# A change to a kernel

A Trainium2 kernel in raw Bass. Each change is traced through the code before it is run; then its result is given, and at the end why.

## The inputs

From the reference program:

~~~python
D_MODEL = 1024
BATCH = 1
SEQ = 256
DEPTH = 1
ATT_HEADS = 8
ATT_KV_HEADS = 2
ATT_HEAD_DIM = 64
ATT_GROUP = ATT_HEADS // ATT_KV_HEADS
WINDOW = 128
ATT_BLOCK = 128
RET_HEADS = 4
RET_KEY_DIM = 128
RET_VAL_DIM = 256
RET_CHUNK = 128
D_FF = -(-8 * D_MODEL // (3 * 256)) * 256
EPS = 1e-6
ATT_Q_W = ATT_HEADS * ATT_HEAD_DIM
ATT_KV_W = ATT_KV_HEADS * ATT_HEAD_DIM
RET_QK_W = RET_HEADS * RET_KEY_DIM
RET_V_W = RET_HEADS * RET_VAL_DIM
IN_WIDTHS = (ATT_Q_W, ATT_KV_W, ATT_KV_W, RET_QK_W, RET_QK_W, RET_V_W, RET_V_W, D_MODEL, D_MODEL)
D_IN = sum(IN_WIDTHS)
CHUNK = 64
MIX_A_WIDTH = D_MODEL // 2
MIX_B_WIDTH = D_MODEL - MIX_A_WIDTH
A_GROUPS = 8
A_GROUP_DIM = MIX_A_WIDTH // A_GROUPS
A_BLOCK = 128
B_HEADS = 8
B_HEAD_DIM = MIX_B_WIDTH // B_HEADS
B_LEFT_CHUNKS = 8
B_BAND = (B_LEFT_CHUNKS + 1) * CHUNK
REL_CLIP = 128
PEER_HEADS = 8
PEER_NKEYS = 128
PEER_EXPERTS = PEER_NKEYS * PEER_NKEYS
PEER_QDIM = 256
PEER_HALF = PEER_QDIM // 2
PEER_TOPK = 16
def setup_inputs(seed=0):
    out = dict(first_inputs(seed))
    for name, value in second_inputs(seed + 1).items():
        if name != "x":
            out[name + "_2"] = value
    return out
def setup_inputs(seed=0):
    import zlib
    import numpy as np
    out = dict(_drawn_inputs(seed))
    spreads = {}
    factors = {'norm_mix': 3.041,
     'att_sinks': 9.862,
     'ret_gn_gain': 6.869,
     'norm_ffn': 3.694,
     'ln_mix_g_2': 3.991,
     'gmlp_norm_g_2': 20.04,
     'q_norm_g_2': 8.0,
     'k_norm_g_2': 8.0,
     'rel_bias_2': 22.477,
     'ln_ffn_g_2': 64.0,
     'gmlp_b_s_2': 3.485}
    for name, (base, spread) in spreads.items():
        noise = np.random.default_rng([zlib.crc32(name.encode()), seed]).standard_normal(out[name].shape)
        drawn = base * np.exp(spread * noise) if base else spread * noise
        out[name] = __import__('jax').numpy.asarray(drawn.astype(out[name].dtype))
    for name, factor in factors.items():
        out[name] = (out[name] * factor).astype(out[name].dtype)
    return out
~~~

## The kernel

This version passes the check below. Parts that the changes do not touch are left out, as marked.

~~~python
import math
from contextlib import ExitStack
import concourse.bass as bass
from concourse import mybir
def two_block_kernel(
    nc, x, x_t, w_in, att_sinks, w_att_o, w_ret_o, w_out, norm_ffn, w_gate, w_up, w_down,
    final_norm, seam_cols, w_in_2, gmlp_norm_g_2, gmlp_ws_t, rel_bias_2,
    w_out_2, ln_ffn_g_2, peer_w_query_2, peer_keys_t, peer_uv, out,
):
    f32, f32r, u32 = mybir.dt.float32, mybir.dt.float32r, mybir.dt.uint32
    ALU, ACT, AX = mybir.AluOpType, mybir.ActivationFunctionType, mybir.AxisListType
    ds = bass.ds
    P = 128
    S, D = x.shape[1], x.shape[2]
    TB = S // P
    KD = D // P
    EPS = 1e-6
    MASKED = -1e30
    HEADS, KV_HEADS, HD = 8, 2, 64
    GROUP = HEADS // KV_HEADS
    RH, RK, RV = 4, 128, 256
    FF = w_gate.shape[2]
    IN2 = w_in_2.shape[2]
    HALF = D // 2
    NKEYS, TOPK, PEER_HEADS = 128, 16, 8
    HP = 2 * PEER_HEADS
    REL = rel_bias_2.shape[2]
    CHUNK = 512
    AQ, AK, AV, RQ, RKO, RVO = 0, 512, 640, 768, 1280, 1792
    RG, GA, GR = 2816, 3840, 4864
    IN1 = w_in.shape[2]
    slopes = [2.0 ** (-8.0 * (h + 1) / HEADS) for h in range(HEADS)]
    log_decay = [math.log(1.0 - 2.0 ** (-5.0 - h)) for h in range(RH)]
    RET_SCALE = RK ** -0.5
    HD_SCALE = HD ** -0.5
    C_IN, C_ATT, C_RET, C_OUT, C_FF, C_DOWN, C_IN2, C_OUT2, C_QUERY, C_END = 0, 12, 14, 16, 18, 29, 40, 45, 47, 51
    N_FF = FF // 256
    assert N_FF == C_DOWN - C_FF == C_IN2 - C_DOWN
    def numbered(*groups):
        at, first = 0, {}
        for name, count in groups:
            first[name] = at
            at += count
        return first
    TR = numbered(("q_att", 2), ("k_att", 1), ("ret_qk", 4), ("p_att", 6),
                  ("ret", 4), ("merged", 4), ("norm2", 4), ("ff", 11), ("norm3", 4),
                  ("qk_band", 4), ("p_0", 2), ("p_1a", 2), ("mixed_00", 1), ("p_1b", 2), ("norm4_00", 1), ("mixed_01", 1),
# ... lines 48 to 54 stand in the diff
                  ("s_1", 2), ("s_2", 2), ("s_3", 2))
    RS = numbered(("norm1", 1), ("ret", 1), ("norm2", 2), ("final", 2), ("band", 1), ("gate", 1), ("norm4", 2))
    NORM = numbered(("norm2", 1), ("norm3", 1), ("norm4", 1))
    HEAD_Q = CHUNK // 2
    M_SECOND = C_OUT2 + 1
    RIGHT_FILLED, LEFT_FILLED = C_OUT2 + 1, C_OUT2 + 2
    FILLED_FIRST, FILLED_SECOND = C_OUT2 + 3, C_OUT2 + 4
    FREED_OUT2 = [(C_OUT2 + 1) // 2 + 1, C_OUT2 // 2 + 1]
    FREED_SECOND = [FREED_OUT2[1] + 2, FREED_OUT2[1] + 1]
    SCORE_JOBS = [(0, 0, 4), (0, 4, 4), (1, 0, 2), (1, 4, 2), (1, 2, 2), (1, 6, 2)]
    PAIRS = HEADS // 2
    FIRST_HEADS, LAST_HEADS = (0, 1, 4, 5), (2, 3, 6, 7)
    PROBS_AT = {(b, h0 + h): 4 * n + h * (b + 1) for n, (b, h0, hn) in enumerate(SCORE_JOBS) for h in range(hn)}
    G_RET, G_BS, G_Q, G_K, G_MIX, G_COLS = 0, 8, 16, 17, 18, 32
    SC_MIX, SC_AQ, SC_FFN, SC_FINAL, SC_IN2, SC_PEER, SC_COLS = 0, 2, 4, 6, 8, 10, 12
    SCALES = numbered(("norm1", 1), ("norm2", 2), ("final", 1), ("norm4", 2))
    RING = 8
    ROWS = PEER_HEADS * TOPK
    APART = TOPK - 2
    WARM = 11
    ctx = ExitStack()
    with ctx:
        def sb(name, shape, dt=f32):
            return ctx.enter_context(nc.sbuf_tensor(name, shape, dt))
        def sem(name):
            return ctx.enter_context(nc.semaphore(name))
        RAW, BIG, ARENA = 4 * 2048, TB * IN1 + 512, 12288
        AT_RAW = 0
        AT_BIG = AT_RAW + RAW
        AT_ARENA = AT_BIG + BIG
        AT_SPARE = AT_ARENA + ARENA
# ... lines 86 to 162 left out
        bn = sb("bn", [P, TB * RH, 6])
        mv = sb("mv", [P, TB * RH, 2])
        T = AT_BIG + 8192
        tk_work = at("tk_work", T, [P, 2 * P])
        tk_rest = at("tk_rest", T + 256, [P, 2 * P])
        cand = at("cand", T + 512, [P, TOPK * TOPK])
        cand_rest = at("cand_rest", T + 768, [P, TOPK * TOPK])
        hit = at("hit", T + 1024, [P, TOPK, TOPK])
        expert = [at(f"expert{i}", T + 1280 + TOPK * i, [P, TOPK], u32) for i in range(2)]
        diag = [at(f"diag{i}", T + 1536 + 128 * i, [P, P]) for i in range(4)]
        tk_top = sb("tk_top", [P, 2, TOPK])
        tk_ix = sb("tk_ix", [P, 2, TOPK], u32)
        tk_ixf = sb("tk_ixf", [P, 2, TOPK])
        best = [sb(f"best{i}", [P, TOPK]) for i in range(2)]
        pos = sb("pos", [P, TOPK], u32)
        pos_ij = sb("pos_ij", [P, 2, TOPK], u32)
        pos_f = sb("pos_f", [P, 2, TOPK])
        picked = sb("picked", [P, 2, TOPK])
        eidx_f = sb("eidx_f", [P, TOPK])
        neg_best = [sb(f"neg_best{i}", [P, 1]) for i in range(2)]
        g_exp = [sb(f"g_exp{i}", [P, TOPK]) for i in range(2)]
        g_sum = [sb(f"g_sum{i}", [P, 1]) for i in range(2)]
        g_inv = sb("g_inv", [P, 1])
        g_soft = [sb(f"g_soft{i}", [P, TOPK]) for i in range(2)]
        hid = [sb(f"hid{i}", [P, TOPK]) for i in range(2)]
        hid_g = [sb(f"hid_g{i}", [P, TOPK]) for i in range(2)]
        wgt = [sb(f"wgt{i}", [P, TOPK]) for i in range(2)]
        gemm = [ctx.enter_context(nc.psum_tensor(f"gemm{i}", [P, CHUNK], f32)) for i in range(4)]
        trb = [ctx.enter_context(nc.psum_tensor(f"trb{i}", [P, CHUNK], f32)) for i in range(2)]
        mmb = [ctx.enter_context(nc.psum_tensor(f"mmb{i}", [P, CHUNK], f32)) for i in range(2)]
        x_landed, ident_made = [sem("x_landed0"), sem("x_landed1")], sem("ident_made")
# ... lines 194 to 200 stand in the diff
        xt_hi, xt_split, scale_ready, ws_masked = sem("xt_hi"), sem("xt_split"), sem("scale_ready"), sem("ws_masked")
        w_landed = [[sem(f"w_landed{p}{h}") for h in range(2)] for p in range(2)]
        hi_ready, lo_ready = sem("hi_ready"), sem("lo_ready")
        out2_hi_ready, out2_lo_ready = sem("out2_hi_ready"), sem("out2_lo_ready")
        first_hi_ready, first_lo_ready = sem("first_hi_ready"), sem("first_lo_ready")
        third_landed, fourth_landed = [sem(f"third_landed{q}") for q in range(4)], [sem(f"fourth_landed{q}") for q in range(4)]
        w_used = sem("w_used")
        g_filled = [sem("g_filled0"), sem("g_filled1")]
        g_free = [sem(f"g_free{i}") for i in range(4)]
        tr_hi = sem("tr_hi")
        tr_filled = sem("tr_filled")
        tr_out = [sem("tr_out0"), sem("tr_out1")]
        mm_filled = sem("mm_filled")
        mm_out = [sem("mm_out0"), sem("mm_out1")]
        consts_made, decay_made, decay_masked = sem("consts_made"), sem("decay_made"), sem("decay_masked")
        var_ready, sd_ready = sem("var_ready"), sem("sd_ready")
        normed = sem("normed")
        squared = sem("squared")
        final_ready = sem("final_ready")
        max_ready, exp_done, probs_ready = sem("max_ready"), sem("exp_done"), sem("probs_ready")
        sink_ready = sem("sink_ready")
        ret_kd_ready, ret_qd_ready, ret_ready = sem("ret_kd_ready"), sem("ret_qd_ready"), sem("ret_ready")
        merged_ready, ff_silu_ready = sem("merged_ready"), sem("ff_silu_ready")
        gate_v_ready, gated_ready, qk_normed = sem("gate_v_ready"), sem("gated_ready"), sem("qk_normed")
        rel_filled, rel_stored, rel_loaded = sem("rel_filled"), sem("rel_stored"), sem("rel_loaded")
        expert_ready, best_ready, gexp_done = sem("expert_ready"), sem("best_ready"), sem("gexp_done")
        row_free, row_dotted = sem("row_free"), sem("row_dotted")
        row_landed = [sem(f"row_landed{i}") for i in range(RING)]
        keys_landed = sem("keys_landed")
        v_landed = [sem("v_landed0"), sem("v_landed1")]
        half_added = sem("half_added")
# ... lines 232 to 235 left out
        class Steps:
# ... lines 237 to 246 left out
            def enter(self, i, per, first=0):
                self.before = self.n
                self.n = self.n + (i - first) * per if first else self.n + i * per
            def leave(self, trips, per):
                self.n = self.before + trips * per
# ... lines 252 to 274 left out
        SQUARES = numbered(("norm1", 4), ("norm2", 4), ("final", 8), ("gate", 2), ("norm4", 4))
# ... lines 276 to 278 left out
        def _(sp):
# ... lines 280 to 336 left out
            for n in range(5):
                load(C_IN2 + n, n % 2, w_in_2[0], IN2_COLS[n])
# ... lines 339 to 371 left out
        def _(pool):
# ... lines 373 to 395 left out
            pool.wait_ge(tr_filled, TR["merged"] + 4)
# ... lines 397 to 443 left out
        def _(act):
# ... lines 445 to 473 left out
                act.wait_ge(g_filled[b], c + 1)
                nc.scalar.activation(dst, gemm[2 * par + b][:, 0:width], func, scale=scale).then_inc(g_free[2 * par + b], 1)
            def pairs_out(c, par, dst, scale):
                for b in range(TB):
                    act.wait_ge(g_filled[b], c + 1)
                    nc.scalar.activation(dst(b).rearrange("p (i g d) -> p g i d", i=PAIRS, g=2),
                                         gemm[2 * par + b][:].rearrange("p (g i d) -> p g i d", g=2, i=PAIRS), ACT.Copy,
                                         scale=scale(b)).then_inc(g_free[2 * par + b], 1)
            def chunk_out(c, par, dst, func=ACT.Copy, scale=1.0, width=CHUNK):
                for b in range(TB):
                    tile_out(c, par, b, dst(b), func, scale(b), width)
            def softmax_exp(first, b, heads=range(HEADS)):
                act.wait_ge(max_ready, first + b + 1)
                for h in heads:
                    nc.scalar.activation(probs_of[b][:, h, :], probs_of[b][:, h, :], ACT.Exp, bias=neg_mx[:, b, h:h + 1],
                                         accum_out=den[:, b, h:h + 1]).then_inc(exp_done, 1)
            def tr_out_copy(n, dst, rows=P, scale=1.0, tiles=4):
                act.wait_ge(tr_filled, n + 1)
                nc.scalar.activation(dst, trb[n % 2][0:rows, :].rearrange("p (k t) -> p k t", k=tiles), ACT.Copy, scale=scale).then_inc(tr_out[n % 2], 1)
            def mm_out_copy(n, dst):
                act.wait_ge(mm_filled, n + 1)
                nc.scalar.activation(dst, mmb[n % 2][:], ACT.Copy).then_inc(mm_out[n % 2], 1)
            def hi_columns(name, jobs=range(4), dst=hT[0], gain=None):
                for n in jobs:
                    half, b = job_of(name, n)
                    t = TR[name] + n
                    act.wait_ge(tr_filled, t + 1)
                    if gain is None:
                        nc.scalar.activation(dst[:, 4 * half:4 * half + 4, b * P:(b + 1) * P],
                                             trb[t % 2][:].rearrange("p (k t) -> p k t", k=4), ACT.Copy).then_inc(tr_hi, 1)
                    else:
# ... lines 505 to 511 stand in the diff
                act.wait_ge(mm_filled, m + 1)
                nc.scalar.activation(hT[0][:, 4:8, b * P:(b + 1) * P], mmb[m % 2][:].rearrange("p (k t) -> p k t", k=4), ACT.Copy).then_inc(tr_hi, 1)
            def one_hi_columns(name, half, b):
                t = TR[name]
                act.wait_ge(tr_filled, t + 1)
                nc.scalar.activation(hT[0][:, 4 * half:4 * half + 4, b * P:(b + 1) * P], trb[t % 2][:].rearrange("p (k t) -> p k t", k=4),
                                     ACT.Copy).then_inc(tr_hi, 1)
            def norm_behind(name, c):
                residual_in(c, 0)
                hi_at(c + 1, quarters=(0, 1))
                hi_columns(name, (0, 1))
                hi_at(c + 1, quarters=(2, 3))
                squares(0, 1)
                residual_in(c, 1)
                hi_columns(name, (2, 3))
                root_of(name, 0)
                squares(1, 1)
                root_of(name, 1)
            for q in range(4):
                if q < 3:
                    act.wait_ge(xt_landed[q], 16)
                for k in (2 * q, 2 * q + 1):
                    nc.scalar.activation(hT[0][:, k, :], xT[:, k, :], ACT.Copy, scale=gains[:, G_MIX + k:G_MIX + k + 1]).then_inc(xt_hi, 1)
                for k in (2 * q, 2 * q + 1):
                    act.wait_ge(first_landed[k], 16)
                    nc.scalar.activation(first_part_of(w_split[0], k), first_raw(k), ACT.Copy).then_inc(first_k_hi, 1)
            hi_at(1, n=512, quarters=(0, 1, 2))
            for b in range(TB):
                act.wait_ge(x_landed[b], 16)
                for half in range(2):
                    squares(b, half)
# ... lines 543 to 566 left out
            softmax_exp(0, 0)
            hi_at(4, quarters=(1, 2, 3))
            chunk_out(3, 1, lambda b: proj[:, b, RKO:RKO + CHUNK], scale=scale_of(SC_MIX))
            softmax_exp(0, 1)
# ... lines 571 to 581 left out
            for b in range(TB):
# ... lines 583 to 585 left out
                nc.scalar.activation(attT[0][:, :, b * P:(b + 1) * P], mmb[m % 2][:].rearrange("p (k t) -> p k t", k=4), ACT.Copy).then_inc(tr_hi, 1)
# ... lines 587 to 592 left out
            for c in (8, 9, 10, 11):
                if c > 8:
                    hi_at(c + 1, n=(1024 if c + 1 < C_ATT else 512))
                if c == C_ATT - 1:
                    hi_columns("ret", (0, 1), gain=G_RET)
                chunk_out(c, c % 2, lambda b: proj[:, b, GA + (c - 8) * CHUNK:GA + (c - 7) * CHUNK], ACT.Sigmoid, scale=scale_of(SC_MIX))
                if c == 8:
                    root("ret", TB * RH)
            hi_at(13, n=512, quarters=(0,))
            hi_columns("ret", (2, 3), gain=G_RET)
# ... lines 603 to 606 left out
            hi_columns("merged", (0, 1))
            hi_at(16)
            hi_columns("merged", (2, 3))
# ... lines 610 to 613 left out
            norm_behind("norm2", C_OUT + 1)
# ... lines 615 to 620 left out
            def ff_hi(f, par):
                p = (TR["ff"] + par) % 2
                act.wait_ge(tr_filled, f + (TR["ff"] + 1))
                nc.scalar.activation(ffT[0][:, ds(f * 2, 2), :].rearrange("p k t -> p (k t)"), trb[p][:], ACT.Copy).then_inc(tr_hi, 1)
            hi_at(C_FF + 1)
            scaled("norm2", 2)
# ... lines 627 to 651 left out
            def in2_hi(n, **kw):
                hi_at(C_IN2 + n, **kw)
            def squares_of(b, half, at, ready, count):
                act.wait_ge(ready, count)
# ... lines 656 to 660 left out
            act.wait_ge(seam_ready, 1)
            hi_columns("norm3", (0, 1), gain=G_MIX)
            in2_hi(0, quarters=(0, 1, 2, 3))
            def seam_squares(b):
                for half in range(2):
                    squares_of(b, half, 0, g_free[2 * half + b], (C_IN2 - 2 + half) // 2 + 1)
# ... lines 667 to 670 left out
            hi_columns("norm3", (2, 3), gain=G_MIX)
# ... lines 672 to 680 left out
            def in2_out(n, func=ACT.Copy):
                chunk_out(C_IN2 + n, n % 2, lambda b: proj2[:, b, IN2_COLS[n]:IN2_COLS[n] + CHUNK], func, scale=scale_of(SC_IN2))
            def in2_pairs_out(n):
                pairs_out(C_IN2 + n, n % 2, lambda b: proj2[:, b, IN2_COLS[n]:IN2_COLS[n] + CHUNK], scale_of(SC_IN2))
            def key_columns(b):
                tr_out_copy(TR["qk_band"] + 2 * b + 1, kT2[:, :, b * P:(b + 1) * P], scale=gains[:, G_K:G_K + 1])
            def qk_squares(n):
                for b in range(TB):
                    act.wait_ge(g_free[2 * n + b], (C_IN2 + n) // 2 + 1)
# ... lines 690 to 701 left out
            for b in range(TB):
                act.wait_ge(g_free[b], (C_IN2 + 2) // 2 + 1)
# ... lines 704 to 708 left out
            root("gate", TB)
            softmax_exp(2, 0)
            in2_hi(4, quarters=(2, 3))
            in2_out(3)
            def probs_columns(jobs):
                for n in jobs:
                    tr_out_copy(P_BAND[n], probs_t[:, 4 * n:4 * n + 4, :])
            def gmlp_u(b):
                tile_out(C_IN2 + 4, 0, b, proj2[:, b, 0:HALF], ACT.Gelu_apprx_tanh, scale=scales[:, SC_IN2 + b:SC_IN2 + b + 1])
            def out2_hi(quarters):
                for q in quarters:
                    act.wait_ge(w_landed[1][q // 2], landed(C_OUT2))
                    nc.scalar.activation(out2_split[0][q][:], raw[:, 1, q // 2, (q % 2) * 1024:(q % 2 + 1) * 1024], ACT.Copy).then_inc(out2_hi_ready, 1)
            def out2_main_hi(q):
                hi(C_OUT2 - 1, 0, landed(C_OUT2 + 1), quarters=(q,))
            def first_hi(quarters):
                for q in quarters:
                    act.wait_ge(w_landed[1][q // 2], landed(C_QUERY))
                    nc.scalar.activation(first_split[0][q][:], query_raw(0, q, FIRST_COLS), ACT.Copy).then_inc(first_hi_ready, 1)
            def query_hi(n, quarters):
                for q in quarters:
                    if n < 2:
                        act.wait_ge(w_landed[(C_QUERY + n) % 2][q // 2], landed(C_QUERY + n))
                    else:
                        act.wait_ge((third_landed if n == 2 else fourth_landed)[q], 16)
                    if n == 1:
                        act.wait_ge(lo_ready, 4 * M_SECOND + q + 1)
                    elif q < 3:
                        act.wait_ge(w_used, 3 * (M_SECOND + n - 1) + q + 1)
                    else:
                        act.wait_ge(g_filled[1], FILLED_SECOND + n - 1 if n else RIGHT_FILLED)
# ... lines 740 to 749 stand in the diff
            gmlp_u(0)
            probs_columns((2, 3))
            out2_hi((3,))
            out2_main_hi(0)
            one_hi_columns("mixed_00", 0, 0)
            out2_main_hi(1)
            probs_columns((4, 5))
            out2_main_hi(2)
            gmlp_u(1)
            nc.scalar.preload_act_table(ACT.Sqrt)
            out2_main_hi(3)
            first_hi((0, 1))
            residual_in(C_OUT2, 0)
            squares(0, 0)
            one_hi_columns("norm4_00", 0, 0)
            first_hi((2, 3))
            residual_in(C_OUT2 + 1, 0)
            squares(0, 1)
            one_hi_columns("norm4_10", 1, 0)
            root_of("norm4", 0)
            one_hi_columns("mixed_01", 0, 1)
            def query_scale(b):
                return scales[:, SC_PEER + b:SC_PEER + b + 1]
            def first_query():
                scaled("norm4", 1)
                act.wait_ge(g_filled[0], FILLED_FIRST)
                nc.scalar.activation(neg_dist[:], gemm[2][:, 0:HEAD_Q], ACT.Copy, scale=query_scale(0)).then_inc(g_free[2], 1)
                values_hi(1)
                t = TR["first_q"]
                act.wait_ge(tr_filled, t + 1)
                for i, turned in enumerate((age, q_pos)):
# ... lines 781 to 847 left out
                return lambda: query_columns(n, b)
            def scored(n, b):
                return lambda: scores_out(n, b)
            weigh(0, 0, 0, after={0: split(1, 0), 1: split(1, 1), 2: split(1, 2), 4: split(1, 3), 5: taken(0, 1), 7: turned(0, 1), 9: scored(0, 1),
                               15: taken(1, 0)})
            weigh(1, 1, 0, after={1: turned(1, 0), 2: scored(1, 0), 4: split(2, 0), 6: split(2, 1), 8: split(2, 2), 9: taken(1, 1), 10: split(2, 3),
                               12: turned(1, 1), 14: scored(1, 1)})
            weigh(2, 0, 0, after={5: taken(2, 0), 8: turned(2, 0), 10: scored(2, 0), 13: split(3, 0)})
            weigh(3, 1, 0, after={0: split(3, 1), 3: split(3, 2), 4: taken(2, 1), 5: split(3, 3), 8: turned(2, 1), 10: scored(2, 1)})
            weigh(4, 0, 0, after={4: taken(3, 0), 7: turned(3, 0), 9: scored(3, 0)})
            weigh(5, 1, 0, after={5: taken(3, 1), 8: turned(3, 1), 10: scored(3, 1)})
            for n in range(6, PEER_HEADS):
                weigh(n, n % 2, 0)
            weigh(PEER_HEADS, 0, 1)
            with act.Fori(0, 3) as i:
                for par in range(2):
                    weigh(i * 2 + (PEER_HEADS + 1 + par), 1 - par, 1)
            weigh(TB * PEER_HEADS - 1, 1, 1, exp_next=False)
        @block.vector
        def _(dve):
            me = Steps(dve, dve_step)
            V = nc.vector
            V.memset(warm[:], 0.0).then_inc(warm_made, 1)
            def lo(prev, par, n=1024, quarters=range(4)):
                for q in quarters:
                    dve.wait_ge(hi_ready, prev * 4 + (q + 1))
                    V.tensor_tensor(w_split[1][:, q, 0:n], raw[:, par, q // 2, (q % 2) * n:(q % 2 + 1) * n],
                                    w_split[0][:, q, 0:n].bitcast(f32), ALU.subtract).then_inc(lo_ready, 1)
            def lo_at(c, **kw):
                lo(c - 1, c % 2, **kw)
            def lo_columns(name, jobs=range(4), gain=None):
# ... lines 879 to 890 stand in the diff
                                                         op0=ALU.mult, op1=ALU.subtract)
                        ins.then_inc(tr_out[t % 2], 1)
            def one_lo_columns(name, half, b):
                t = TR[name]
                dve.wait_ge(tr_hi, SPLIT[name] + 1)
                cols = slice(b * P, (b + 1) * P)
                V.tensor_tensor(hT[1][:, 4 * half:4 * half + 4, cols], trb[t % 2][:].rearrange("p (k t) -> p k t", k=4),
                                hT[0][:, 4 * half:4 * half + 4, cols].bitcast(f32), ALU.subtract).then_inc(tr_out[t % 2], 1)
            def copy_out_tr(n, dst, src):
                dve.wait_ge(tr_filled, n + 1)
                V.tensor_copy(dst, src).then_inc(tr_out[n % 2], 1)
            def inverse_root(at, width, job, dst=None, done=None):
                dve.wait_ge(sd_ready, job + 1)
                r, t, v = rstd[:, at:at + width], newton[:, at:at + width], var[:, at:at + width]
                me.link(V.reciprocal(r, sd[:, at:at + width]))
                if width == 1:
                    me.link(V.tensor_scalar(t, r, r, v, ALU.mult, ALU.mult))
                else:
                    me.link(V.tensor_tensor(t, r, r, ALU.mult))
                    me.link(V.tensor_tensor(t, t, v, ALU.mult))
                me.link(V.tensor_scalar(t, t, -0.5, 1.5, ALU.mult, ALU.add))
                ins = V.tensor_tensor(r if dst is None else dst, r, t, ALU.mult)
                if done is None:
                    me.link(ins)
                else:
                    ins.then_inc(done, 1)
            def both_variances(at, eps=EPS):
                return V.scalar_tensor_tensor(out=var[:, at // 2:at // 2 + TB], in0=ss[:, at:at + 2 * TB:2], scalar=eps, in1=ss[:, at + 1:at + 2 * TB:2],
                                              op0=ALU.add, op1=ALU.add)
            def variance(name, b):
                dve.wait_ge(squared, SQUARES[name] + (4 if b else 2 if name == "norm4" else 3))
# ... lines 922 to 1023 left out
            for b in range(TB):
                lo_at(8, quarters=(b,))
                m = MM["o_att"] + b
                dve.wait_ge(tr_hi, SPLIT["att"] + b + 1)
# ... lines 1028 to 1044 left out
            inverse_root(0, TB * RH, RS["ret"])
# ... lines 1046 to 1061 left out
            lo_columns("ret", (0, 1), gain=G_RET)
            lo_at(13, n=512, quarters=(0,))
            lo_columns("ret", (2, 3), gain=G_RET)
# ... lines 1065 to 1073 left out
            for n in range(2):
# ... lines 1075 to 1083 left out
                lo_columns("merged", (2 * n, 2 * n + 1))
# ... lines 1085 to 1116 left out
            norm_behind("norm2", C_OUT + 1, ffn_row, SC_FFN)
# ... lines 1118 to 1122 left out
            def ff_lo(f, par):
                p = (TR["ff"] + par) % 2
                dve.wait_ge(tr_hi, f + (SPLIT["ff"] + 1))
# ... lines 1126 to 1135 left out
            ff_up(C_FF + 9, 1)
            ff_lo(8, 0)
            lo_at(C_DOWN, n=512)
            ff_up(C_FF + 10, 0)
            ff_lo(9, 1)
            lo_at(C_DOWN + 1, n=512)
            ff_lo(10, 0)
            with dve.Fori(0, 4) as i:
                for j in range(2):
                    lo(i * 2 + (C_DOWN + 1 + j), (C_DOWN + 2 + j) % 2, n=512)
            dve.wait_ge(late_landed, 4 * 16)
            V.tensor_tensor(gains[:, G_MIX:G_MIX + KD], seam[:, 0, :], seam[:, 1, :], ALU.mult).then_inc(seam_ready, 1)
            last = C_DOWN + 10
            for q in range(4):
                dve.wait_ge(hi_ready, 4 * (last - 1) + q + 1)
                V.tensor_tensor(w_split[1][:, q, CHUNK:2 * CHUNK], raw[:, last % 2, q // 2, (q % 2) * CHUNK:(q % 2 + 1) * CHUNK],
                                w_split[0][:, q, CHUNK:2 * CHUNK].bitcast(f32), ALU.subtract).then_inc(lo_ready, 1)
            def in2_lo(n, **kw):
                lo_at(C_IN2 + n, **kw)
            dve.wait_ge(aux_landed, 16)
            V.memset(ws_t[64:P, :, 0:64], 0.0).then_inc(ws_masked, 1)
            def down_in(b, halves=range(2)):
                dve.wait_ge(g_filled[b], C_IN2)
                for n in halves:
                    xs = x_sb[:, b, n * CHUNK:(n + 1) * CHUNK]
                    V.tensor_tensor(xs, gemm[2 * n + b][:], xs, ALU.add).then_inc(g_free[2 * n + b], len([c for c in range(C_DOWN, C_IN2) if c % 2 == n]))
            def times_gain(b):
                dve.wait_ge(tr_filled, TR["norm3"] + 2 * b + 2)
                dve.wait_ge(squared, SQUARES["final"] + 2 * (b + 1))
                for n in range(2):
                    cols = slice(n * CHUNK, (n + 1) * CHUNK)
                    V.tensor_tensor(x_sb[:, b, cols], x_sb[:, b, cols], final_row[:, cols], ALU.mult).then_inc(final_ready, 1)
            down_in(0)
            lo_columns("norm3", (0, 1), gain=G_MIX)
            in2_lo(0, quarters=(0, 1, 2))
            down_in(1, (0,))
            in2_lo(0, quarters=(3,))
            down_in(1, (1,))
            lo_columns("norm3", (2, 3), gain=G_MIX)
            times_gain(0)
            in2_lo(1, quarters=(0,))
            dve.wait_ge(squared, SQUARES["final"] + 4)
            both_variances(0).then_inc(var_ready, 1)
            times_gain(1)
            in2_lo(1, quarters=(1,))
            first, v, s2 = scales[:, SC_FINAL:SC_FINAL + TB], var[:, 2:2 + TB], newton[:, 4:4 + TB]
            inverse_root(0, TB, RS["final"], dst=first)
            in2_lo(1, quarters=(2,))
            dve.wait_ge(squared, SQUARES["final"] + 8)
            me.link(V.tensor_tensor(s2, ss[:, 4:8:2], ss[:, 5:8:2], ALU.add))
            me.link(V.tensor_tensor(s2, s2, first, ALU.mult))
            me.link(V.tensor_tensor(s2, s2, first, ALU.mult))
            V.tensor_scalar(v, s2, EPS, None, ALU.add).then_inc(var_ready, 1)
            in2_lo(1, quarters=(3,))
            inverse_root(2, TB, RS["final"] + 1, dst=s2)
            V.tensor_tensor(scales[:, SC_IN2:SC_IN2 + TB], s2, first, ALU.mult).then_inc(scale_ready, 1)
            in2_lo(2, quarters=(0, 1, 2))
            def head_squares(n):
                dve.wait_ge(qk_squared, TB * (n + 1))
                me.link(V.tensor_reduce(ss[:, 16 * n:16 * n + 16], sq[:, n].rearrange("p b (h d) -> p (b h) d", d=HD), axis=AX.X, op=ALU.add))
            head_squares(0)
            in2_lo(2, quarters=(3,))
            head_squares(1)
            V.tensor_scalar(var[:, 0:32], ss[:, 0:32], 1.0 / HD, EPS, ALU.mult, ALU.add).then_inc(var_ready, 1)
            inverse_root(0, 32, RS["band"])
            for b in range(TB):
                qk = proj2[:, b, D:2 * D].rearrange("p (n h d) -> p n h d", n=2, d=HD)
                each = rstd[:, 0:32].rearrange("p (n b h) -> p n b h", n=2, b=TB)[:, :, b, :]
                V.tensor_tensor(qk, qk, each.unsqueeze(3).to_broadcast([P, 2, HEADS, HD]), ALU.mult).then_inc(qk_normed, 1)
            def query_band(b):
                t = TR["qk_band"] + 2 * b
# ... lines 1207 to 1226 left out
            in2_lo(3, quarters=(0,))
            dve.wait_ge(toep_masked, 1)
            query_band(0)
            in2_lo(3, quarters=(1,))
# ... lines 1231 to 1233 left out
            in2_lo(3, quarters=(2, 3))
            band_scores((0, 1))
            band_max(0, 2)
            in2_lo(4, quarters=(0,))
            band_scores((2, 3))
            in2_lo(4, quarters=(1,))
# ... lines 1240 to 1247 left out
            def values_lo(b):
                m = MM[f"o_band_{b}"]
                dve.wait_ge(tr_hi, SPLIT[f"values_{b}"] + 1)
# ... lines 1251 to 1264 left out
            def gated(b):
                for n in range(2):
                    dve.wait_ge(mm_out[(MM["gate"] + n) % 2], (MM["gate"] + n) // 2 + 1)
                dve.wait_ge(g_free[b], (C_IN2 + 4) // 2 + 1)
# ... lines 1269 to 1299 left out
            in2_lo(4, quarters=(2,))
            band_max(1, 6)
            in2_lo(4, quarters=(3,))
# ... lines 1303 to 1314 left out
            one_lo_columns("mixed_00", 0, 0)
# ... lines 1316 to 1323 left out
            one_lo_columns("norm4_00", 0, 0)
# ... lines 1325 to 1523 left out
        def _(pe):
# ... lines 1525 to 1551 left out
            def product(c, par, free_at, lhs=hT, k_tiles=KD, width=CHUNK, before={}, ready=None, by_tile=False):
                per = k_tiles // 4
                for q, b in [(q, b) for b in range(TB) for q in range(4)] if by_tile else [(q, b) for q in range(4) for b in range(TB)]:
                    if (q, b) in before:
                        before[q, b]()
                    if b == 0:
                        pe.wait_ge(lo_ready, c * 4 + (q + 1))
                    if ready is not None:
                        ready(q, b)
# ... lines 1561 to 1567 left out
            def product_at(c, **kw):
                product(c, c % 2, c // 2, **kw)
# ... lines 1570 to 1574 left out
            def columns_ready(name):
                def wait(q, b):
                    if q % 2 == 0:
                        tr_ready(TR[name] + [n for n in range(4) if job_of(name, n) == (q // 2, b)][0])
                return wait
# ... lines 1580 to 1584 left out
            def seam_columns(b, halves=range(2)):
                def rows(n, half, b):
                    pe.wait_ge(g_free[2 * half + b], (C_IN2 - 2 + half) // 2 + 1)
                    return x_sb[:, b, half * CHUNK:(half + 1) * CHUNK]
                columns("norm3", rows, [2 * b + half for half in halves])
# ... lines 1590 to 1635 left out
            product_at(1, width=256)
            product_at(2, before={(1, 0): lambda: turn_query_heads((0,)), (2, 0): lambda: turn_query_heads((1,)), (3, 0): turn_key_heads})
            product_at(3, before={(q, 0): (lambda q=q: att_scores((2 * q, 2 * q + 1))) for q in range(3)})
            product_at(4)
            product_at(5, before={(1, 0): lambda: turn_ret((0, 1)), (2, 0): lambda: turn_ret((2, 3))})
# ... lines 1641 to 1692 left out
            product_at(6, before={**{(q, 0): (lambda q=q: turn_probs("p_att", 0, (2 * q, 2 * q + 1))) for q in range(3)}, (3, 0): lambda: ret_scores((0, 1))})
            product_at(7, before={(0, 0): lambda: ret_scores((2, 3)), (1, 0): lambda: att_values(0), (2, 0): lambda: att_values(1), (3, 0): ret_state})
            product_at(8, before={(1, 0): lambda: ret_out((0, 1)), (2, 0): lambda: ret_out((2, 3))})
            for c in range(9, C_ATT):
                product_at(c)
# ... lines 1698 to 1705 left out
            product_at(C_ATT, lhs=attT, k_tiles=4, before={(0, 0): lambda: columns("ret", ret_rows, (0, 1)), (2, 0): lambda: columns("ret", ret_rows, (2, 3))})
            product_at(C_ATT + 1, lhs=attT, k_tiles=4)
            product_at(C_RET, ready=columns_ready("ret"))
            product_at(C_RET + 1, before={(2, 0): lambda: columns("merged", merged_rows, (0, 1))})
            product_at(C_OUT, before={(1, 1): lambda: columns("merged", merged_rows, (2, 3))}, ready=columns_ready("merged"))
            product_at(C_OUT + 1, by_tile=True, before={(2, 1): norm_columns("norm2", 0)})
            n_ff = TR["ff"]
# ... lines 1713 to 1722 left out
            product_at(C_FF, by_tile=True, ready=columns_ready("norm2"), before={(3, 0): norm_columns("norm2", 1)})
# ... lines 1724 to 1730 left out
                quarters = (1, 0, 2, 3) if f == 0 else range(4)
                if f == 0:
                    tr_ready(n_ff)
                for q, b in [(q, b) for q in quarters for b in range(TB)]:
                    k, n = q // 2, q % 2
                    if b == 0:
                        pe.wait_ge(lo_ready, 4 * c + q + 1)
                    if q == 0 and f > 0:
                        tr_ready(n_ff + f)
                    if f == 0 and k == 0:
                        pe.wait_ge(g_free[2 * n + b], C_DOWN // 2 + (1 - n))
                    last = three(gemm[2 * n + b][:], [a[:, 2 * f + k, :] for a in ffT], [w[:, q, 0:CHUNK] for w in w_split], b,
                                 f == 0 and k == 0, False)
                    if f > 0 or q > 1:
                        done(q, b, last)
                    elif q == 0 and b == TB - 1:
                        last.then_inc(w_used, 2)
                if f == 0:
                    ff_rows_turned(5, 0)
            for b in range(TB):
                for f, q in [(f, q) for f in (9, 10) for q in range(4)] if b == 0 else [(f, q) for q in range(4) for f in (9, 10)]:
                    k, n = q // 2, q % 2
                    if b == 0:
                        pe.wait_ge(lo_ready, 4 * (C_DOWN + f) + q + 1)
                        if q == 0:
                            tr_ready(n_ff + f)
                    cols = slice((f - 9) * CHUNK, (f - 8) * CHUNK)
                    last = three(gemm[2 * n + b][:], [a[:, 2 * f + k, :] for a in ffT], [w[:, q, cols] for w in w_split], b, False, f == 10 and k == 1)
                    if f == 10 and q == 3:
                        last.then_inc(g_filled[b], 2)
                    elif f == 10 and b == TB - 1:
                        last.then_inc(w_used, 1 if q else 4)
                    if b == 1 and f == 10 and q == 0:
                        seam_columns(0)
            product_at(C_IN2, by_tile=True, ready=columns_ready("norm3"), before={(3, 0): lambda: seam_columns(1, (0,)), (0, 1): lambda: seam_columns(1, (1,))})
            product_at(C_IN2 + 1)
            product_at(C_IN2 + 2)
            def turn_band(b, is_k):
                if not is_k:
                    pe.wait_ge(qk_normed, b + 1)
                at = D + HALF * is_k
                turn(TR["qk_band"] + 2 * b + is_k, [proj2[:, b, at + i * P:at + (i + 1) * P] for i in range(PAIRS)])
            def score_band(jobs):
                for n in ((0, 1) if jobs[0] == 0 else (2, 3) if jobs[0] == 2 else ()):
                    tr_ready(TR["qk_band"] + n)
                scores("s_band", lambda rows, i: kT2[rows, i, :], jobs)
            product_at(C_IN2 + 3, before={(0, 0): lambda: turn_band(0, 0), (0, 1): lambda: turn_band(0, 1), (1, 0): lambda: turn_band(1, 0),
                                          (1, 1): lambda: turn_band(1, 1), (2, 0): lambda: score_band((0, 1)), (3, 0): lambda: score_band((2, 3))})
            def turn_band_probs(jobs):
                for n in jobs:
                    b, h0, hn = SCORE_JOBS[n]
                    pe.wait_ge(probs_ready, TB + (1, 1, 2, 2, 3, 3)[n])
                    turn(P_BAND[n], [probs_of[b][:, h0 + h, kb * P:(kb + 1) * P] for h in range(hn) for kb in range(b + 1)])
            def band_values(b, pairs=range(PAIRS)):
                if 0 in pairs:
                    for n in ((0, 1), (2, 3, 4, 5))[b]:
                        tr_ready(P_BAND[n])
                    for t in range(b + 1):
                        pe.wait_ge(g_free[2 + t], (C_IN2 + 3) // 2 + 1)
                bank = mm_bank(MM[f"o_band_{b}"])
                for i in pairs:
                    for kb in range(b + 1):
                        for g in range(2):
                            h = 2 * i + g
                            last = nc.tensor.matmul(bank[g * HD:(g + 1) * HD, i * P:(i + 1) * P], proj2[:, kb, 2 * D + h * HD:2 * D + (h + 1) * HD],
                                                    probs_t[:, PROBS_AT[b, h] + kb, :], start=(kb == 0), stop=(kb == b))
                if PAIRS - 1 in pairs:
                    last.then_inc(mm_filled, 1)
            def gate():
# ... lines 1800 to 1818 left out
            product_at(C_IN2 + 4, by_tile=True, before={
# ... lines 1820 to 1829 left out
            def out2_a(q, b):
                pe.wait_ge(out2_lo_ready, q + 1)
                if q == 0:
                    pe.wait_ge(g_free[2 + b], (C_IN2 + 3) // 2 + 1)
                mixed_ready(q, b)
                filled(q, b, steps(gemm[2 + b][:], lambda i, q, j: out2_split[i][q][:, j * CHUNK:(j + 1) * CHUNK], q, b))
            def out2_b(q, b, ks=(0, 1)):
                pe.wait_ge(lo_ready, 4 * C_OUT2 + q + 1)
                if q == 0:
                    pe.wait_ge(g_free[b], (C_IN2 + 4) // 2 + 1)
# ... lines 1840 to 1973 left out
~~~

## The check

Each version is built for the chip and then run in the instruction-level simulator with its race detector on. The run must end, and the outputs must be finite and agree with the reference within bounds. A version can fail by a data race, a semaphore race, a deadlock, NaN or inf, wrong values, a read of memory that it has not written, or a refusal by the build. The simulator fills memory that was never written with NaN and refuses most reads of bytes that still belong to an earlier tile.

## Change 1, to the kernel above

~~~diff
--- before.py
+++ after.py
@@ -48,7 +48,7 @@
                   ("norm4_10", 1), ("first_q", 1), ("norm4_01", 1), ("second_q", 1), ("norm4_11", 1),
                   ("q_0_1", 1), ("q_1", 2), ("q_2", 2), ("q_3", 2))
     P_BAND = [TR["p_0"], TR["p_0"] + 1, TR["p_1a"], TR["p_1a"] + 1, TR["p_1b"], TR["p_1b"] + 1]
-    SPLIT = numbered(("att", 2), ("ret", 4), ("merged", 4), ("norm2", 4), ("ff", 11), ("norm3", 4), ("values_0", 1), ("mixed_00", 1), ("norm4_00", 1),
+    SPLIT = numbered(("att", 2), ("ret", 4), ("merged", 4), ("norm2", 4), ("ff", 11), ("values_0", 1), ("mixed_00", 1), ("norm4_00", 1),
                      ("norm4_10", 1), ("mixed_01", 1), ("values_1", 1), ("norm4_01", 1), ("norm4_11", 1))
     MM = numbered(("s_att", 6), ("ret_s", 4), ("o_att", 2), ("ret_state", 2), ("ret_o", 4),
                   ("s_band", 6), ("o_band_0", 1), ("gate", 2), ("o_band_1", 1), ("first_s", 1), ("second_s", 1), ("s_0_1", 1),
@@ -194,7 +194,7 @@
         warm_made = sem("warm_made")
         aux_landed, sinks_landed = sem("aux_landed"), sem("sinks_landed")
         ffn_landed, late_landed = sem("ffn_landed"), sem("late_landed")
-        seam_ready = sem("seam_ready")
+        seam_ready, seam_hi = sem("seam_ready"), sem("seam_hi")
         toep_landed, toep_masked, qk_squared = sem("toep_landed"), sem("toep_masked"), sem("qk_squared")
         xt_landed, w_first = [sem(f"xt_landed{i}") for i in range(3)], [sem(f"w_first{i}") for i in range(6)]
         first_k_hi, first_k_lo = sem("first_k_hi"), sem("first_k_lo")
@@ -505,7 +505,10 @@
                         for k in range(4):
                             ins = nc.scalar.activation(dst[:, 4 * half + k, b * P:(b + 1) * P], trb[t % 2][:, k * P:(k + 1) * P], ACT.Copy,
                                                        scale=gains[:, gain + 4 * half + k:gain + 4 * half + k + 1])
-                        ins.then_inc(tr_hi, 1)
+                            if name == "norm3":
+                                ins.then_inc(seam_hi, 1)
+                        if name != "norm3":
+                            ins.then_inc(tr_hi, 1)
             def values_hi(b):
                 m = MM[f"o_band_{b}"]
                 act.wait_ge(g_filled[b], C_IN2 + 5)
@@ -740,10 +743,10 @@
                     nc.scalar.activation(query_main(0, n, q), query_raw(n, q, QUERY_COLS[n]), ACT.Copy).then_inc(hi_ready, 1)
             out2_hi((0, 1))
             probs_columns((0, 1))
+            softmax_exp(2, 1, FIRST_HEADS)
             for n in (4, 5):
                 act.wait_ge(mm_out[(MM["s_band"] + n) % 2], (MM["s_band"] + n) // 2 + 1)
             out2_hi((2,))
-            softmax_exp(2, 1, FIRST_HEADS)
             values_hi(0)
             softmax_exp(2, 1, LAST_HEADS)
             nc.scalar.preload_act_table(ACT.Gelu_apprx_tanh)
@@ -879,12 +882,15 @@
                 for n in jobs:
                     half, b = job_of(name, n)
                     t = TR[name] + n
-                    dve.wait_ge(tr_hi, SPLIT[name] + n + 1)
+                    if name != "norm3":
+                        dve.wait_ge(tr_hi, SPLIT[name] + n + 1)
                     if gain is None:
                         V.tensor_tensor(hT[1][:, 4 * half:4 * half + 4, b * P:(b + 1) * P], trb[t % 2][:].rearrange("p (k t) -> p k t", k=4),
                                         hT[0][:, 4 * half:4 * half + 4, b * P:(b + 1) * P].bitcast(f32), ALU.subtract).then_inc(tr_out[t % 2], 1)
                     else:
                         for k in range(4):
+                            if name == "norm3":
+                                dve.wait_ge(seam_hi, 4 * n + k + 1)
                             g = gain + 4 * half + k
                             ins = V.scalar_tensor_tensor(out=hT[1][:, 4 * half + k, b * P:(b + 1) * P], in0=trb[t % 2][:, k * P:(k + 1) * P],
                                                          scalar=gains[:, g:g + 1], in1=hT[0][:, 4 * half + k, b * P:(b + 1) * P].bitcast(f32),
~~~

### Trace

1. The diff, hunk by hunk.
- Hunk 1 drops `("norm3", 4)` from `SPLIT`; every later `SPLIT` entry, a count on `tr_hi`, falls by 4.
- Hunk 2 adds the semaphore `seam_hi`.
- Hunk 3, ScalarE `hi_columns`: for "norm3" each of the four activations of a job increments `seam_hi`, and none increments `tr_hi`. It reads the PSUM tensor `trb[t % 2]` and writes `hT[0]`.
- Hunk 4, ScalarE: `softmax_exp(2, 1, FIRST_HEADS)` moves ahead of the two `mm_out` waits and `out2_hi((2,))`. It touches `probs_of[1]`, `neg_mx`, `den`, `max_ready`, `exp_done`.
- Hunk 5, VectorE `lo_columns`: for "norm3" the `tr_hi` wait is replaced by `dve.wait_ge(seam_hi, 4 * n + k + 1)` before each k. It reads `trb[t % 2]`, `gains`, `hT[0]`, writes `hT[1]`, increments `tr_out`.

2. Counts on `tr_hi`. Before "norm3" the groups give 2 + 4 + 4 + 4 + 11 = 25. In the old code "norm3" took 26 to 29 and `SPLIT["values_0"]` was 29. Now `SPLIT["values_0"]` is 25, `mixed_00` 26, `norm4_00` 27, `norm4_10` 28, `mixed_01` 29, `values_1` 30. ScalarE's order after the seam is `values_hi(0)` (26), `one_hi_columns("mixed_00", ...)` (27), `norm4_00` (28), `norm4_10` (29), `mixed_01` (30), `values_hi(1)` (31). `values_lo(0)` waits for `SPLIT["values_0"] + 1` = 26, and each later wait is also its entry plus one. The counts agree. Is `SPLIT["norm3"]` still looked up? In `lo_columns` only under `if name != "norm3"`, so the printed lines raise no missing key.

3. Counts on `seam_hi`. ScalarE runs `hi_columns("norm3", (0, 1), gain=G_MIX)` and later `(2, 3)`. Job 0 raises 1 to 4, job 1 raises 5 to 8, job 2 raises 9 to 12, job 3 raises 13 to 16. VectorE waits for `4 * n + k + 1`: 1 at n = 0, k = 0; 7 at n = 1, k = 2; 16 at n = 3, k = 3. Only ScalarE increments, from one strict FIFO queue, and each increment sits on the activation itself. Every wait is reachable and names the matching activation. The old waits on 26 to 29 were reachable at the same points or later, so no new cycle arises.

4. Data order for `hT[0]` and `gains`. VectorE's instruction k reads `hT[0][:, 4 * half + k, b * P:(b + 1) * P]`, written by ScalarE's activation k of the same job, whose increment the wait counts. That read is ordered. `gains[:, G_MIX:G_MIX + KD]` is written by VectorE with `then_inc(seam_ready, 1)`; ScalarE has `act.wait_ge(seam_ready, 1)` before job 0, and VectorE waits on that activation, so the chain covers VectorE's own read of `gains`. TensorE's fill is covered by `act.wait_ge(tr_filled, t + 1)` through the same chain.

5. The PSUM bank `trb`. `TR["norm3"]` = 2 + 1 + 4 + 6 + 4 + 4 + 4 + 11 = 36, so jobs 0 to 3 use t = 36, 37, 38, 39 and `trb[0]`, `trb[1]`, `trb[0]`, `trb[1]`. Each `trb` is `[P, CHUNK]` in f32, 512 × 4 = 2048 bytes per partition, one bank's worth. The four k slices are columns 0:128, 128:256, 256:384 and 384:512 of that tensor, over all 128 partitions.

6. Can ScalarE and VectorE be in one bank together? Job 0, by hand:
- ScalarE k = 0 reads `trb[0][:, 0:128]` and sets `seam_hi` to 1.
- ScalarE k = 1 reads `trb[0][:, 128:256]`; no wait stands between the activations in `for k in range(4)`.
- VectorE passes `wait_ge(seam_hi, 1)` and runs `scalar_tensor_tensor(... in0=trb[t % 2][:, k * P:(k + 1) * P] ...)` on `trb[0][:, 0:128]`.
Nothing orders VectorE's k = 0 read against ScalarE's k = 1, 2, 3 reads. VectorE's k = 1 is unordered against ScalarE's k = 2, 3, and k = 2 against k = 3. Only k = 3, waiting for 4, comes after all of ScalarE's reads. The old `dve.wait_ge(tr_hi, SPLIT[name] + n + 1)` counted the fourth activation and kept VectorE out until ScalarE had finished the bank; hunk 5 removes that wait for "norm3".

7. Do two reads of disjoint columns conflict? The Trainium skill, "PSUM — Partial Sum Buffer", states that two different engines in the same bank and quadrant at once raise a collision error, ScalarE read with VectorE read included, whether or not the columns differ, and that guards must go by bank. Both engines cover all four quadrants here. The missing order is in the printed lines and repeats in jobs 1, 2 and 3. VectorE may at times arrive late, behind `down_in(0)`, but that is timing and no semaphore enforces it. This is a PSUM bank conflict.

8. Release of the bank. `ins.then_inc(tr_out[t % 2], 1)` stays on VectorE's k = 3, which follows `seam_hi` ≥ 4n + 4, so TensorE's next fill still comes after both engines. That side holds.

9. The moved `softmax_exp(2, 1, FIRST_HEADS)`. It keeps `act.wait_ge(max_ready, first + b + 1)` = 4 and handles heads 0, 1, 4, 5. By `SCORE_JOBS` these belong to jobs 2 `(1, 0, 2)` and 3 `(1, 4, 2)`; jobs 4 and 5 hold heads 2, 3, 6, 7. `MM["s_band"]` = 6 + 4 + 2 + 2 + 4 = 18, so the passed waits are `mm_out[0]` ≥ 12 (job 22) and `mm_out[1]` ≥ 12 (job 23), the score jobs of the last heads. Those waits still precede `out2_hi((2,))` and `softmax_exp(2, 1, LAST_HEADS)`. The order of increments on `exp_done` is unchanged. The bodies of `band_max` and `band_scores` and the placement of `probs_of` are left out, so what count 4 of `max_ready` covers is not settled by the printed lines.

10. Could the move deadlock? ScalarE now waits on `max_ready` ≥ 4 before `out2_hi((2,))`. A cycle needs VectorE to wait for `out2_hi_ready` ≥ 3 before raising that count. The printed VectorE order has `band_max(1, 6)` between `in2_lo(4, quarters=(2,))` and `(3,)`, which depend on `in2_hi(4, quarters=(2, 3))`, issued earlier on ScalarE. No printed line shows such a cycle; the lines around 1240 to 1299 are left out. Any fault here would also come after the seam in program order.

11. Weighing. The semaphore counts on `tr_hi` and `seam_hi` agree, the SBUF reads are ordered, and the new semaphore adds one to the total. The one fault that follows from the printed lines is the unordered pair of ScalarE and VectorE reads of `trb[0]` in job 0 of "norm3", present on every schedule and met before the moved softmax. The forecast is a data race of the PSUM bank kind; a pass would need the detector to overlook read against read in one bank.

Verdict before the run: it fails with a data race (chance of passing: 14 in 100).

### Result

The version failed with a data race.

~~~text
PsumBankConflict: PSUM bank conflict (core 0): DVE READ(trb0) and the earlier Activation READ(trb0) both use PSUM bank 4, partitions 0-31, and nothing orders them: the earlier instruction is Activation instruction #308 and engine DVE is only synchronized with Activation instructions through #305.
Prior Instruction I-1422 : ACT Activation out=[dt.float32r@hT_hi_set+768:[[2048, 128], [1, 128]]] in=[dt.float32@trb0_set+384:[[512, 128], [1, 128]], 0, dt.float32@gains_xT_set+21:[[2080, 128], [1, 1]], 0] func=ActivationFunctionType.Copy  update:S[seam_hi]++1
Current Instruction I-3890 : DVE TensorScalarPtr wait:S[seam_hi]>=1 out=[dt.float32r@hT_lo_set:[[2048, 128], [1, 128]]] in=[dt.float32@trb0_set:[[512, 128], [1, 128]], dt.float32@gains_xT_set+18:[[2080, 128], [1, 1]], dt.float32@hT_hi_set:[[2048, 128], [1, 128]]] op0=AluOpType.mult reverse0=False op1=AluOpType.subtract reverse1=False apply_transpose=False is_tensor_scalar_addr=False is_scalar_tensor_tensor=True is_tensor_tensor_scan=False negate_second_output=False 
~~~

## Why change 1 failed

Another version passed the same check. Against the failing version (the hunks that bear on the fault; 3 others are left out):

~~~diff
--- before.py
+++ after.py
@@ -48,7 +48,7 @@
                   ("norm4_10", 1), ("first_q", 1), ("norm4_01", 1), ("second_q", 1), ("norm4_11", 1),
                   ("q_0_1", 1), ("q_1", 2), ("q_2", 2), ("q_3", 2))
     P_BAND = [TR["p_0"], TR["p_0"] + 1, TR["p_1a"], TR["p_1a"] + 1, TR["p_1b"], TR["p_1b"] + 1]
-    SPLIT = numbered(("att", 2), ("ret", 4), ("merged", 4), ("norm2", 4), ("ff", 11), ("values_0", 1), ("mixed_00", 1), ("norm4_00", 1),
+    SPLIT = numbered(("att", 2), ("ret", 4), ("merged", 4), ("norm2", 4), ("ff", 11), ("norm3", 4), ("values_0", 1), ("mixed_00", 1), ("norm4_00", 1),
                      ("norm4_10", 1), ("mixed_01", 1), ("values_1", 1), ("norm4_01", 1), ("norm4_11", 1))
     MM = numbered(("s_att", 6), ("ret_s", 4), ("o_att", 2), ("ret_state", 2), ("ret_o", 4),
                   ("s_band", 6), ("o_band_0", 1), ("gate", 2), ("o_band_1", 1), ("first_s", 1), ("second_s", 1), ("s_0_1", 1),
@@ -505,10 +505,7 @@
                         for k in range(4):
                             ins = nc.scalar.activation(dst[:, 4 * half + k, b * P:(b + 1) * P], trb[t % 2][:, k * P:(k + 1) * P], ACT.Copy,
                                                        scale=gains[:, gain + 4 * half + k:gain + 4 * half + k + 1])
-                            if name == "norm3":
-                                ins.then_inc(seam_hi, 1)
-                        if name != "norm3":
-                            ins.then_inc(tr_hi, 1)
+                        ins.then_inc(tr_hi, 1)
             def values_hi(b):
                 m = MM[f"o_band_{b}"]
                 act.wait_ge(g_filled[b], C_IN2 + 5)
@@ -882,15 +879,12 @@
                 for n in jobs:
                     half, b = job_of(name, n)
                     t = TR[name] + n
-                    if name != "norm3":
-                        dve.wait_ge(tr_hi, SPLIT[name] + n + 1)
+                    dve.wait_ge(tr_hi, SPLIT[name] + n + 1)
                     if gain is None:
                         V.tensor_tensor(hT[1][:, 4 * half:4 * half + 4, b * P:(b + 1) * P], trb[t % 2][:].rearrange("p (k t) -> p k t", k=4),
                                         hT[0][:, 4 * half:4 * half + 4, b * P:(b + 1) * P].bitcast(f32), ALU.subtract).then_inc(tr_out[t % 2], 1)
                     else:
                         for k in range(4):
-                            if name == "norm3":
-                                dve.wait_ge(seam_hi, 4 * n + k + 1)
                             g = gain + 4 * half + k
                             ins = V.scalar_tensor_tensor(out=hT[1][:, 4 * half + k, b * P:(b + 1) * P], in0=trb[t % 2][:, k * P:(k + 1) * P],
                                                          scalar=gains[:, g:g + 1], in1=hT[0][:, 4 * half + k, b * P:(b + 1) * P].bitcast(f32),
~~~

The fault is the new wait `dve.wait_ge(seam_hi, 4 * n + k + 1)` in `lo_columns`. In job 0 of "norm3", t = 36 selects `trb[0]`. ScalarE issues four activations on that bank with no wait between them, each incrementing `seam_hi`. VectorE's k = 0 instruction needs only `seam_hi` ≥ 1. The message shows this pair: I-3890 waits `S[seam_hi]>=1` and reads `trb0_set` at offset 0; I-1422 reads `trb0_set+384` (k = 3, 3 × 128) with gain column 21 = 18 + 3. VectorE is synchronized through #305, the k = 0 activation; #308 is three later.

The rule comes from the Trainium skill, "PSUM — Partial Sum Buffer": two engines may not access one bank and quadrant together, reads against reads and disjoint columns included. The message agrees.

The passing kernel has the same reads of `trb[t % 2]`. There `ins.then_inc(tr_hi, 1)` sits on the fourth activation only, and `dve.wait_ge(tr_hi, SPLIT[name] + n + 1)` precedes all four VectorE reads. The repair restores both lines, and `("norm3", 4)` in `SPLIT` so the counts 26 to 29 exist again. This orders the engines by bank, a real cure. By the same page a chip would be harmed when the reads overlap: a collision error and wrong read data (not run).

The trace in hindsight. Steps 6 and 7 decided it: step 6 listed VectorE's k = 0 read as unordered against ScalarE's k = 1, 2, 3 reads of `trb[0]`, and the message names the k = 3 pair; step 7 applied the bank rule. Steps 9 and 10 rested on left-out lines (`band_max`, `band_scores`, the placement of `probs_of`), and step 2 checked `SPLIT["norm3"]` on printed lines only. The trace named no second fault. Three hunks of the repair are left out, so the printed lines do not show whether it keeps the moved `softmax_exp(2, 1, FIRST_HEADS)`, and the doubts of steps 9 and 10 stay open. The message settles step 11's doubt: the detector does report read against read in one bank.

To carry over. When a wait on a whole PSUM tile is split into per-slice waits so that a second engine starts early, check whether the first engine still reads other columns of the same bank and quadrant with nothing to order the two; while they share that bank and quadrant, the second engine must be ordered behind the last of these reads, for example by a wait that counts it.
